# A change to a kernel

A Trainium2 kernel in raw Bass. Each change is traced through the code before it is run; then its result is given, and at the end why.

## The inputs

From the reference program:

~~~python
D_MODEL = 1024
BATCH = 1
SEQ = 256
DEPTH = 1
PLE_DIM = 256
SGU_CHUNK = 128
SGU_GROUPS = 8
SGU_WIDTH = D_MODEL
SGU_GROUP_DIM = SGU_WIDTH // SGU_GROUPS
ATT_HEADS = 16
HEAD_DIM = 64
ATT_WIDTH = ATT_HEADS * HEAD_DIM
MOBA_BLOCK = 256
MOBA_TOPK = 3
Q_CHUNK = 64
REL_BUCKETS = 32
REL_MAX_DIST = 1024
D_FF = 4 * D_MODEL
EPS = 1e-6
SPLITS = (SGU_WIDTH, SGU_WIDTH, ATT_WIDTH, ATT_WIDTH, ATT_WIDTH, D_MODEL, D_MODEL)
IN_COLS = sum(SPLITS)
_gather_blocks = jax.vmap(jax.vmap(lambda blocks, idx: blocks[idx]))
SSD_HEAD_DIM = 64
D_SSD = D_MODEL
SSD_HEADS = D_SSD // SSD_HEAD_DIM
SSD_GROUPS = 2
SSD_STATE = 128
CONV_K = 4
SSD_CHUNK = 128
CONV_CH = D_SSD + 2 * SSD_GROUPS * SSD_STATE
ATTN_HEAD_DIM = 64
D_ATTN = D_MODEL
ATTN_Q_HEADS = D_ATTN // ATTN_HEAD_DIM
ATTN_KV_HEADS = 2
Q_PER_KV = ATTN_Q_HEADS // ATTN_KV_HEADS
D_KV = ATTN_KV_HEADS * ATTN_HEAD_DIM
WINDOW = 128
ATTN_SCALE = ATTN_HEAD_DIM ** -0.5
D_MIX = D_SSD + D_ATTN
MOE_GROUPS = 8
TOP_K = 2
def setup_inputs(seed=0):
    out = dict(first_inputs(seed))
    for name, value in second_inputs(seed + 1).items():
        if name != "x":
            out[name + "_2"] = value
    return out
def setup_inputs(seed=0):
    import zlib
    import numpy as np
    out = dict(_drawn_inputs(seed))
    spreads = {}
    factors = {'ln_v_g': 3.988,
     'ln_v_b': 6.666,
     'norm_ple_g': 5.083,
     'conv_b_2': 2.727,
     'd_skip_2': 6.491,
     'ssd_norm_2': 3.778,
     'attn_sinks_2': 5.111,
     'attn_norm_2': 2.793,
     'norm_ffn_2': 4.178,
     'norm_final_2': 2.818}
    for name, (base, spread) in spreads.items():
        noise = np.random.default_rng([zlib.crc32(name.encode()), seed]).standard_normal(out[name].shape)
        drawn = base * np.exp(spread * noise) if base else spread * noise
        out[name] = __import__('jax').numpy.asarray(drawn.astype(out[name].dtype))
    for name, factor in factors.items():
        out[name] = (out[name] * factor).astype(out[name].dtype)
    return out
~~~

## The kernel

This version passes the check below. Parts that the changes do not touch are left out, as marked.

~~~python
from contextlib import ExitStack
import math
import numpy as np
import concourse.bass as bass
from concourse import mybir
F32 = mybir.dt.float32
F32R = mybir.dt.float32r
I32 = mybir.dt.int32
ALU = mybir.AluOpType
ACT = mybir.ActivationFunctionType
AX_X = mybir.AxisListType.X
P = 128
D = 1024
S = 256
MT = S // P
KT = D // P
HEADS, DH = 16, 64
GROUPS = 8
BUCKETS = 32
D_FF = 4096
FT = D_FF // P
LINE = 512
# ... lines 23 to 30 left out
EARLY = 26
# ... lines 32 to 47 left out
ROWS = {}
# ... lines 49 to 60 left out
def program(nc, x_in, p_in, norm_mix_g, w_in, w_sgu, b_sgu, ln_v_g, ln_v_b, rel_bias, w_out, norm_ffn_g,
            w_ff1, w_ff2, norm_ple_g, w_ple_gate, w_ple_proj, norm_final_g, norm_mix_2, w_in_2, conv_w,
            conv_b, dt_bias, a_log, d_skip, ssd_norm, attn_sinks, attn_norm, w_out_2, norm_ffn_2,
            w_router_group, w_router_expert, w_gate, w_up, w_down, norm_final, bucket_of_line, out):
    line_dram = nc.dram_tensor("bias_line", (HEADS, LINE), F32).ap()
# ... lines 66 to 82 left out
    with ExitStack() as ctx:
        def sb(name, shape, dt=F32):
            return ctx.enter_context(nc.sbuf_tensor(name, shape, dt))
        def sem(name):
            return ctx.enter_context(nc.semaphore(name))
        def in_turn(*phases):
            made = []
            for n, phase in enumerate(phases):
                with ExitStack() as place:
                    owner = ctx if n == len(phases) - 1 else place
                    made += [owner.enter_context(nc.sbuf_tensor(*one_of)) for one_of in phase]
            return made
        raw, w_split, h_lo, slots = in_turn(
            [("raw", [P, RAW, HALF], F32), ("w_split", [P, 2, 2, 2 * HALF], F32R), ("h_lo", [P, KT, S], F32R)],
            [("slots", [P, 6, 4096], F32)])
        h_hi, heT, pick_r, pick_g, put, gates_seen, hT = in_turn(
            [("h_hi", [P, KT, S], F32R)],
            [("heT", [P, 4, P], F32), ("pick", [P, MT, 4, SLOTS], F32R), ("pick_g", [P, MT, 4, SLOTS], F32),
             ("put", [P, MT, P], F32R), ("gates_seen", [P, S], F32)],
            [("hT", [P, KT, S], F32)])
        hid_hi, hid_lo, _, merged_lo, t_hi, t_lo, xeT, _, h_e, y_lo, y_hi, areas = in_turn(
            [("hid_hi", [P, FT, S], F32R), ("hid_lo", [P, FT, S], F32R)],
            [("below_merged", [P, 9, 2048], F32), ("merged_lo", [P, KT, S], F32R)],
# ... lines 106 to 114 stand in the diff
        above = sb("above", [P, P])
        ones = sb("ones", [P, P])
        one = sb("one", [P, 2])
        ffn_scale, mix_scale, neg_mix = sb("ffn_scale", [P, MT]), sb("mix_scale", [P, MT]), sb("neg_mix", [P, MT])
        att_scale = sb("att_scale", [P, MT])
        window = sb("window", [P, S])
        table = sb("table", [BUCKETS + 1, HEADS])
        stats = sb("stats", [P, 16])
        peak = sb("peak", [P, 4, 2])
        head_sum = sb("head_sum", [P, 4, 4])
        sink_e = sb("sink_e", [P, 4, 2])
        heads4 = sb("heads4", [P, 4, HEADS])
        neg_sink = sb("neg_sink", [P, HEADS])
        dtw_hi, dtw_lo = sb("dtw_hi", [P, KT, HEADS], F32R), sb("dtw_lo", [P, KT, HEADS], F32R)
        dts_all = sb("dts_all", [P, 16 * MT * HEADS])
        dtw = dts_all[:, 0:KT * HEADS].rearrange("p (k h) -> p k h", k=KT)
        iota = sb("iota", [P, SLOTS])
        count_i = sb("count_i", [P, NE + 1], I32)
        iota_i = count_i[:, 0:SLOTS]
        def area(n, k=1):
            return areas[:, n:n + k, :].rearrange("p a n -> p (a n)")
        def rows_area(n):
            return area(n).rearrange("p (m c) -> p m c", m=MT)
        def cols_area(n, tiles=KT):
            return area(n, tiles * S // 2048).rearrange("p (k t) -> p k t", k=tiles)
# ... lines 140 to 143 left out
        b_row = area(5)[:, 1024:2048].rearrange("p (g t) -> p g t", g=GROUPS)
        softT_flat = softT[:, :, :].rearrange("p b n -> p (b n)")
        bias = area(7, 2).rearrange("p (h j) -> p h j", h=HEADS)
        w_s = area(7)[:, 0:1024].rearrange("p (g s) -> p g s", g=GROUPS)
        w_sT = area(7)[:, 1024:2048].rearrange("p (g s) -> p g s", g=GROUPS)
        small_rows, final_rows = area(5)[0:NROWS, 0:P], area(5)[0:KT, P:2 * P]
        ln_vecs = rows_area(4)
        hid = area(9)
        final_g = area(8)[:, 0:D]
        xg = rows_area(7)
        p_rows = area(8)[:, 1024:1536].rearrange("p (m c) -> p m c", m=MT)
# ... lines 155 to 157 left out
        q2T, xraw, xc, sz = (cols_area(0), area(1, 2)[:, 0:CT * (S + TAPS - 1)].rearrange("p (c t) -> p c t", c=CT),
                             area(3, 2)[:, 0:CT * S].rearrange("p (c t) -> p c t", c=CT), rows_area(5))
        scale_row = area(6)[:, 0:S]
        xtok, xdt, y, att = rows_area(6), rows_area(7), rows_area(8), rows_area(9)
        k2T = area(4)[:, 1024:1536].rearrange("p (g t) -> p g t", g=2)
        v2 = area(4)[:, 1536:1792].rearrange("p (m c) -> p m c", m=MT)
        b_tok = area(4)[:, 1792:2048].rearrange("p (g n) -> p g n", g=2)
        dt_cols = area(3)[0:HEADS, 0:S]
# ... lines 166 to 172 stand in the diff
        routerw = area(4)[:, 512:512 + KT * (EG + NE)].rearrange("p (k n) -> p k n", k=KT)
        pick = pick_r[:, :, :, :].bitcast(F32)
        gate_of_slot = stats[:, 12:13]
        logits = area(3)[:, 0:144].rearrange("p (m e) -> p m e", m=MT)
        one_hot = area(3)[:, 1100:1100 + 768].rearrange("p (n m e) -> p n m e", n=6, m=MT)
        marks, above_b, ones_b = (area(3)[:, 1100 + 128 * n:1100 + 128 * n + 64].bitcast(mybir.dt.bfloat16) for n in range(3))
        marks = marks.rearrange("p (m e) -> p m e", m=MT)
        def routing(at, *dims):
# ... lines 181 to 183 left out
            return area(3)[:, at:at + n].rearrange(spec, m=MT, **dict(zip(letters, dims)))
        tops, below, firsts, chosen = routing(144, 9), routing(162, 9, EG), routing(306, 9), routing(324, 9, EG)
        rest, tops2, below2, firsts2, chosen2 = (routing(468, 9, EG), routing(612, 9), routing(630, 9, EG), routing(774, 9),
                                                 routing(792, 9, EG))
        steps, from_top, step_exp, group_exp = routing(936, EG), routing(952, EG), routing(968, EG), routing(984, EG)
# ... lines 189 to 196 stand in the diff
        landed = [sem(f"half_landed{s}") for s in range(RAW)]
        w_rounded, w_ready = sem("w_rounded"), sem("w_ready")
        panel_done, emptied_a, emptied_d = sem("panel_done"), sem("emptied_by_scalar"), sem("emptied_by_vector")
        consts_made, ws_masked = sem("consts_made"), sem("ws_masked")
# ... lines 201 to 204 left out
        squares, mean_ready, root_ready, rstd_ready = sem("squares"), sem("mean_ready"), sem("root_ready"), sem("rstd_ready")
        xn_a, xn_d, turned, hT_a, hT_d = sem("xn_by_scalar"), sem("xn_by_vector"), sem("turned"), sem("hT_by_scalar"), sem("hT_by_vector")
# ... lines 207 to 222 left out
        diag_made, diag_taken, xde_ready, state_made, state_ready, off_made = (sem("diag_made"), sem("diag_taken"), sem("xde_ready"),
                                                                               sem("state_made"), sem("state_ready"), sem("off_made"))
        y_gated = sem("y_gated")
        t_made, t_rounded, t_ready, routed, route_max, route_exp, marks_ready, ranks_made, marks_done = (
# ... lines 227 to 232 stand in the diff
        gate_kept, flags_made = sem("gate_kept"), sem("flags_made")
        inverse_ready = sem("inverse_ready")
        z_ready = sem("z_ready")
        b_turned, b_ready, off_taken, att_added = (sem("b_turned"), sem("b_ready"), sem("off_taken"), sem("att_added"))
# ... lines 237 to 265 left out
        def parts(p):
            k, n = shape(p)
            n += P if PANELS[p][0] == "kv2" else 0
            return [w_split[:, 1 - p % 2, i, 0:k * n].rearrange("p (k n) -> p k n", k=k) for i in range(2)]
        def expert_panel(w, e, odd):
# ... lines 271 to 276 stand in the diff
        def turns_before(t):
            return 4 * (t - (t > T_MERGED))
        BESIDE_2 = (("xbc", 1), ("xbc", 2), ("z", 0), ("z", 1))
        FIRST, SECOND = pair_of(AT["z", 0]), pair_of(AT["z", 1])
        X_MLP, X_PLE, X_OUT1, X_MIX2, X_MOE = 4, 8, 10, 14, 18
# ... lines 282 to 298 left out
        def load_rows(eng, names):
            for name in names:
                first, n = ROWS[name]
                src = row_sources[name]
                to = final_rows if name == "norm_final_g" else small_rows[first:first + n]
                if name == "norm_final_g":
                    src = norm_final_g.rearrange("(c p) -> c p", p=P)
                elif name == "conv_w":
# ... lines 307 to 316 left out
        def _(sp):
            sp.dma_start(x[:, :, :], x_in[0].rearrange("(m p) c -> p m c", p=P)).then_inc(x_loaded, 16)
            for q in range(2 * NP):
                p, (kind, j) = q // 2, PANELS[q // 2]
                k = shape(p)[0] // 2
                if q >= RAW:
                    sp.wait_ge(w_ready, q - RAW + 1)
                sp.dma_start(loaded(q),
                             panel_source(kind, j)[:, k * (q % 2):k * (q % 2) + k, :]).then_inc(landed[q % RAW], 16)
                if q == 0:
# ... lines 327 to 333 stand in the diff
                    sp.dma_start(ln_vecs[:, 1, :], ln_v_b.to_broadcast([P, D])).then_inc(ln_loaded, 16)
                    sp.dma_start(b_row.rearrange("p g t -> p (g t)"),
                                 b_sgu.rearrange("a g t -> a (g t)").to_broadcast([P, D])).then_inc(ln_loaded, 16)
                if q == 11:
# ... lines 338 to 348 stand in the diff
                    for e in range(2):
                        if isinstance(i, int) and (w, i) == ("gate", 0):
                            sp.wait_ge(turned, turns_before(T_SSD) + 4)
                        elif isinstance(i, int) and (w, i, e) == ("up", 0, 0):
                            sp.wait_ge(w_ready, 2 * NP)
                        elif isinstance(i, int) and (w, i, e) in (("up", 0, 1), ("down", 0, 0)):
                            sp.wait_ge(panel_done, NP - 1)
                        elif isinstance(i, int) and (w, i) in (("down", 0), ("gate", 1)):
                            sp.wait_ge(panel_done, NP)
                        cond = {} if beyond is None else {"cond": tokens[e] > beyond}
                        sp.dma_start(expert_panel(w, e, odd)[:, part, :],
                                     weights[0, 2 * pair + e].rearrange("(p k) n -> p k n", p=P)[:, part, :],
                                     **cond).then_inc(pair_landed["odd_gate" if w == "gate" and odd else w, half], 16)
            def tokens_of(pair, e):
                return sp.value_load(count_i[0:1, bass.ds(2 * pair + e, 1)], min_val=0, max_val=S)
# ... lines 364 to 370 stand in the diff
                for i in (EARLY + 1, EARLY + 2):
                    next_load("up", i)
                    next_load("gate", i + 1)
                    next_load("down", i)
                next_load("up", EARLY + 3)
                next_load("down", EARLY + 3)
                for i in range(EARLY + 4, PAIRS - 1):
                    next_load("gate", i)
                    next_load("up", i)
                    next_load("down", i)
                for w in ("gate", "up", "down"):
                    next_load(w, PAIRS - 1)
# ... lines 383 to 388 stand in the diff
            with sp.If(fullest > SLOTS):
                with sp.Fori(1, PASSES) as r:
                    for w in ("gate", "up", "down"):
                        load(w, r * PAIRS, 0, 0, r * SLOTS)
                    load("gate", r * PAIRS + 1, 1, 1, r * SLOTS)
                    rest_of_pass(r * PAIRS, r * SLOTS)
            for n in range(2 * MT):
                m, part = n // 2, slice(512 * (n % 2), 512 * (n % 2) + 512)
                sp.wait_ge(out_ready, n + 1)
                sp.dma_start(out[0, P * m:P * m + P, part], xn[:, m, part]).then_inc(out_stored, 16)
            sp.wait_ge(out_stored, 32 * MT)
        @block.gpsimd
        def _(pool):
            link = linker(pool, pool_step)
            for made in (ident[:, :], window[:, :]):
# ... lines 404 to 406 left out
            nc.gpsimd.affine_select(out=ident[:, :], in_=ident[:, :], compare_op=ALU.not_equal, fill=1.0, base=0,
# ... lines 408 to 422 left out
            pool.dma_start(line_dram, soft[0:HEADS, :, :].rearrange("p a b -> p (a b)")[:, 0:LINE]).then_inc(line_stored, 16)
            pool.wait_ge(line_stored, 16)
            pool.wait_ge(sgu_mixed, 4)
            pool.dma_start(bias, bass.AP(line_dram.tensor, 0, [[1, P], [LINE, HEADS], [1, S]])).then_inc(bias_loaded, 16)
# ... lines 427 to 436 left out
            pool.wait_ge(turned, turns_before(T_MIX2) + 4)
# ... lines 438 to 454 left out
            for half in range(2):
                pool.wait_ge(x_ready, X_OUT1 + 2 * half + 2)
                for m in range(MT):
# ... lines 458 to 460 left out
                    nc.gpsimd.tensor_tensor(to, row, gain, ALU.mult).then_inc(t_made, 1)
# ... lines 462 to 465 left out
        def _(act):
            link = linker(act, act_step)
            act_ = nc.scalar.activation
            def sum_squares(src, n, squared, first=0):
                for i in range(D // n):
                    part = slice(n * i, n * i + n)
                    last = act_(squared[:, 0, part], src[:, 0, part], ACT.Square,
                                accum_out=stats[:, first + i:first + i + 1])
                last.then_inc(squares, 1)
# ... lines 475 to 487 left out
            def turn(t, places=range(4)):
                _, gain = TURNS[t]
                for b in places:
                    act.wait_ge(turned, turns_before(t) + b + 1)
                    for k in (2 * b, 2 * b + 1):
                        psum = turn_bank(t, b)[:, S * (k % 2):S * (k % 2) + S]
                        last = act_((hT if t == T_FFN2 else h_hi)[:, k, :], psum, ACT.Copy, scale=col(gain, k) if gain else 1.0)
                    last.then_inc(hT_a, 1)
            def split(*halves):
                for q in halves:
# ... lines 498 to 566 left out
            def round_merged(n, first, last_one, groups):
                act.wait_ge(merged, n)
                act_(merged_hi[:, first:last_one, :], sgbT[:, first:last_one, :], ACT.Copy, scale=0.5).then_inc(hT_a, groups)
            def head_turned(n):
# ... lines 571 to 573 left out
                act_(softT[:, n % 2, :], banks[6 + n % 2][:, 0:384], ACT.Copy).then_inc(softT_ready, 1)
# ... lines 575 to 680 left out
            act.wait_ge(heads_loaded, 64)
# ... lines 682 to 740 left out
            act_(rows_area(0)[:, 0, :], att[:, 0, :], ACT.Square, accum_out=stats[:, 0:1]).then_inc(squares, 1)
# ... lines 742 to 759 left out
            last.then_inc(squares, 1)
# ... lines 761 to 777 left out
            last.then_inc(squares, 1)
            norm(T_FFN2, MT)
            act.wait_ge(rstd_ready, norms[0])
            for m in range(MT):
                act.wait_ge(t_made, 3 + m)
# ... lines 783 to 787 left out
            def gather(couple, half, bank=0):
                act.wait_ge(gathered, 4 * couple + 2 * half + 1)
                act_(xeT[:, 4 * half:4 * half + 2].rearrange("p k o s -> p (k o s)"), banks[bank][:, :], ACT.Copy).then_inc(xe_a, 1)
            def experts(couple, odd, first=False, last=False):
                i = 2 * couple + odd
                closing = odd and last
                act.wait_ge(gated, 2 * i + 2)
                act_(h_e[:, :], banks[2][:, :], ACT.Silu).then_inc(silu_ready, 1)
                if odd and not last:
                    gather(couple + 1, 0)
                act.wait_ge(he_turned, i + 1)
                act_(heT[:, :, :].rearrange("p c s -> p (c s)"), banks[2][:, :], ACT.Copy).then_inc(heT_ready, 1)
                act.wait_ge(put_turned, i + 1)
                if not first:
                    act.wait_ge(ye_d, i)
                act_(gates_seen[:, :], banks[3][:, 0:S], ACT.Copy, accum_out=gate_of_slot).then_inc(gate_kept, 1)
                if odd and not last:
                    gather(couple + 1, 1)
                act.wait_ge(gate_kept, i + 1)
                for half in range(2):
                    if closing and half == 0:
                        act.wait_ge(half_downed, couple + 1)
                    else:
                        act.wait_ge(downed, 2 * i + 2)
                    act_(y_hi[:, 512 * half:512 * half + 512], banks[half][:, :], ACT.Copy, scale=gate_of_slot).then_inc(ye_a, 1)
# ... lines 813 to 838 left out
            act_(xn[:, 0, 512:], banks[5][:, :], ACT.Square, accum_out=stats[:, 2:3]).then_inc(squares, 1)
            norm(None, MT)
        @block.tensor
        def _(pe):
            mm, turn_tile = nc.tensor.matmul, nc.tensor.transpose
# ... lines 844 to 847 left out
            def turn(t, places=range(4)):
                src, _ = TURNS[t]
                for b in places:
                    for k in (2 * b, 2 * b + 1):
                        for m in range(MT):
                            at = S * (k % 2) + P * m
                            last = turn_tile(turn_bank(t, b)[:, at:at + P], src[:, m, P * k:P * k + P], ident[:, :])
                    last.then_inc(turned, 1)
            def hT_ready(t, k=KT - 1):
                pe.wait_ge(hT_d, 4 * t + k // 2 + 1)
            def product(psum, a, a_at, b, b_at, start, stop, shared=False):
                for n, (i, j) in enumerate(((0, 0), (0, 1), (1, 0))):
                    last = mm(psum, a[i][a_at], b[j][b_at], start=(start and n == 0), stop=(stop and n == 2),
# ... lines 861 to 906 left out
            def score_pair(j):
# ... lines 908 to 910 left out
                for e in range(2):
                    mm(banks[4 + e][:, P:384], qT[rows[e], j, P:S], kT[rows[e], j, :], start=True, stop=True)
                for e in range(2):
                    mm(banks[4 + e][:, 0:P], qT[rows[e], j, 0:P], kT[rows[e], j, 0:P], start=True, stop=True).then_inc(scored, 1)
            def turn_pair(j):
                if j:
                    pe.wait_ge(heads_kept, 2 * j)
                for e in range(2):
                    pe.wait_ge(inverse_ready, 2 * j + e + 1)
                    for c in range(3):
                        n = 3 * e + c
                        last = turn_tile(banks[6 + n // 4][:, P * (n % 4):P * (n % 4) + P], soft[:, e, P * c:P * c + P], ident[:, :])
                        if n in (3, 5):
                            last.then_inc(probs_turned, 1)
            def values_pair(j):
                pe.wait_ge(softT_ready, 2 * j + 2)
                for m, tokens in ((0, slice(0, S)), (1, slice(P, S))):
                    for e in range(2):
                        last = mm(banks[7][DH * e:DH * e + DH, S + tokens.start:2 * S], va[:, m, DH * (2 * j + e):DH * (2 * j + e) + DH],
# ... lines 930 to 932 left out
            def turn_probs(n):
# ... lines 934 to 936 left out
                for c in range(3):
                    last = turn_tile(banks[6 + n % 2][:, P * c:P * c + P], soft[:, n % 2, P * c:P * c + P], ident[:, :])
                last.then_inc(probs_turned, 1)
            def values(n, v, c0):
                pe.wait_ge(softT_ready, n + 1)
                bank, b = banks[6 + n % 2], n % 2
                mm(bank[:, 384:448], softT[:, b, 256:384], v[:, 0, c0:c0 + DH], start=True, stop=True)
                mm(bank[:, 448:512], softT[:, b, 0:128], v[:, 0, c0:c0 + DH], start=True, stop=False)
                mm(bank[:, 448:512], softT[:, b, 128:256], v[:, 1, c0:c0 + DH], start=False, stop=True).then_inc(heads_out, 1)
# ... lines 946 to 949 left out
            pe.wait_ge(rows_loaded, 16 * len(ROWS))
            turn_tile(banks[4][:, 0:NROWS], small_rows, ident[0:NROWS, 0:NROWS])
            turn_tile(banks[4][:, NROWS:NROWS + KT], final_rows, ident[0:KT, 0:KT]).then_inc(rows_turned, 1)
            turn(T_MIX, (1, 2))
# ... lines 954 to 961 stand in the diff
            pe.wait_ge(ws_masked, 1)
            for g in range(GROUPS):
                last = turn_tile(banks[6 + g // 4][:, P * (g % 4):P * (g % 4) + P], w_s[:, g, :], ident[:, :])
            last.then_inc(ws_turned, 1)
# ... lines 966 to 971 left out
            for i in range(4):
                for g in (2 * i, 2 * i + 1):
                    for m in range(MT):
                        at = S * (g % 2) + P * m
                        last = mm(banks[4 + i][:, at:at + P], v_rows[:, m, P * g:P * g + P], w_sT[:, g, :], start=True, stop=True)
# ... lines 977 to 1010 left out
            for j in range(8):
                p = AT["ff2", j]
                if j == 3:
                    pe.wait_ge(p_loaded, 16)
                    for k in range(2):
                        for m in range(MT):
                            last = turn_tile(banks[0][:, S * k + P * m:S * k + P * m + P], p_rows[:, m, P * k:P * k + P], ident[:, :])
# ... lines 1018 to 1068 left out
            for m in range(MT):
                last = mm(banks[5][:, P * m:P * m + P], mix_scale[:, m:m + 1].to_broadcast([P, P]), ident[:, :], start=True, stop=True)
# ... lines 1071 to 1073 left out
            for m in range(MT):
                last = turn_tile(banks[4][:, S + HEADS * m:S + HEADS * m + HEADS], dt_cols[:, P * m:P * m + P],
                                 ident[0:HEADS, 0:HEADS])
# ... lines 1077 to 1095 left out
            mm(banks[7][:, 32:48], ones[:, :], a[:, 0, :], start=True, stop=True).then_inc(sums_made, 1)
            banks_empty(p)
            def score_pair_2(j):
# ... lines 1099 to 1102 left out
                for e in range(2):
                    mm(banks[4 + e][:, S:384], q2T[rows[e], j, 0:P], k2T[rows[e], j // 4, 0:P], start=True, stop=True)\
# ... lines 1105 to 1121 left out
            def project_out(j, first, last_one, quarters=range(4), fresh=None):
                p = AT["wo2", j]
                for k in (k for c in quarters for k in (2 * c, 2 * c + 1)):
# ... lines 1125 to 1128 left out
                    for m in range(MT):
                        ins = product(banks[4 + 2 * m + j % 2][:, :], h, (every, k, slice(P * m, P * m + P)),
                                      parts(p), (every, k, every), first and k == 0, last_one and k == KT - 1)
# ... lines 1132 to 1135 left out
            for m in range(MT):
                for g in range(SSD_G):
                    last = mm(banks[5][:, 256 * m + P * g:256 * m + P * g + P], xc[:, 8 + g, P * m:P * m + P],
# ... lines 1139 to 1143 left out
            for b in range(4):
# ... lines 1145 to 1148 left out
                for c in range(4):
                    last = turn_tile(x_turn_bank(b)[:, P * c:P * c + P], xc[:, 4 * half + c, P * m:P * m + P], ident[:, :])
# ... lines 1151 to 1156 left out
            for g in range(SSD_G):
                last = turn_tile(banks[5][:, P * g:P * g + P], xc[:, 8 + g, 0:P], ident[:, :])
            last.then_inc(b_turned, 1)
            def diagonal(m):
# ... lines 1161 to 1163 left out
                for n in range(HEADS):
                    if n % 4 == 0:
                        pe.wait_ge(decay_ready, 4 * m + n // 4 + 1)
                    last = mm(banks[SECOND + n // 8][:, DH * (n % 8):DH * (n % 8) + DH], decay[:, n, :],
                              xdt[:, m, DH * n:DH * n + DH], start=True, stop=True)
                last.then_inc(diag_made, 1)
            def segments(*places):
                for n in places:
# ... lines 1172 to 1174 left out
                    for i in range(4):
                        last = mm(banks[FIRST + n % 2][:, P * i:P * i + P], a[:, m, 4 * q + i:4 * q + i + 1].to_broadcast([P, P]),
# ... lines 1177 to 1189 left out
            for g in range(SSD_G):
                last = mm(banks[FIRST + g][:, :], b_tok[:, g, :], xde[:, 512 * g:512 * g + 512], start=True, stop=True)
# ... lines 1192 to 1196 left out
            for g in range(SSD_G):
                last = mm(banks[SECOND + g][:, :], xc[:, 10 + g, P:S], state[:, 512 * g:512 * g + 512], start=True, stop=True)
# ... lines 1199 to 1211 left out
            turn(T_FFN2, (0, 1))
            project_out(1, True, True, (2, 3))
            pe.wait_ge(router_loaded, 32)
            def route(half):
                pe.wait_ge(hT_d, 4 * T_FFN2 + half + 1)
                pe.wait_ge(hT_a, 4 * T_FFN2 + half + 1)
                for m in range(MT):
                    for k in range(4 * half, 4 * half + 4):
                        last = mm(banks[m][:, 0:72], hT[:, k, P * m:P * m + P], routerw[:, k, :], start=(k == 0), stop=(k == KT - 1))
                return last
            route(0)
            pe.wait_ge(x_ready, X_MIX2)
# ... lines 1224 to 1230 stand in the diff
            mm(ranks[:, 0:NE], above_b, marks[:, 0, :], start=True, stop=True)
            mm(ranks[:, NE:2 * NE], ones_b, marks[:, 0, :], start=True, stop=False)
            mm(ranks[:, NE:2 * NE], above_b, marks[:, 1, :], start=False, stop=True)
            mm(ranks[:, 2 * NE:3 * NE], ones_b, marks[:, 0, :], start=True, stop=False)
            mm(ranks[:, 2 * NE:3 * NE], ones_b, marks[:, 1, :], start=False, stop=True).then_inc(ranks_made, 1)
            def gather(couple, half, first_bank=0):
                for b in range(2):
                    for k in range(4 * half + 2 * b, 4 * half + 2 * b + 2):
                        for m in range(MT):
                            for t in (t_hi, t_lo):
                                last = mm(banks[first_bank + b][:, S * (k % 2):S * (k % 2) + S], t[:, m, P * k:P * k + P],
# ... lines 1242 to 1245 left out
            def scatter_half(half, m, closing=False):
                for y in (y_hi, y_lo):
                    last = mm(banks[4 + 2 * m + half][:, :], put[:, m, :], y[:, 512 * half:512 * half + 512],
# ... lines 1249 to 1255 left out
            def last_scatter(final):
# ... lines 1257 to 1260 left out
                    last = scatter_half(0, m, True)
                last.then_inc(half_scattered, 1)
                pe.wait_ge(ye_a, 4 * final + 4)
                pe.wait_ge(ye_d, 2 * final + 2)
# ... lines 1265 to 1271 stand in the diff
                for w, bank, done in (("gate", banks[2], gated), ("up", banks[3], upped)):
                    if w == "up" and not first_one:
                        pe.wait_ge(put_ready, i)
# ... lines 1275 to 1285 stand in the diff
                    pe.wait_ge(ye_a, 2 * i)
                    pe.wait_ge(ye_d, i)
                if odd and not last_one:
                    pe.wait_ge(picked, couple + 2)
                    gather(couple + 1, 0)
                if not odd and not first_one:
                    scatter()
                pe.wait_ge(he_ready, i + 1)
                for c in range(4):
                    last = turn_tile(banks[2][:, P * c:P * c + P], h_e[:, :].rearrange("s (p c) -> s c p", c=4)[:, c, :], ident[:, :])
                last.then_inc(he_turned, 1)
                pe.wait_ge(picked_g, couple + 1)
                for m in range(MT):
                    last = turn_tile(banks[3][:, P * m:P * m + P], pick_g[:, m, 2 * odd:2 * odd + 2, :].rearrange("p e s -> p (e s)"),
                                     ident[:, :])
                last.then_inc(put_turned, 1)
                if odd and not last_one:
                    pe.wait_ge(xe_a, 2 * couple + 3)
                    pe.wait_ge(xe_d, 2 * couple + 3)
                    gather(couple + 1, 1)
                if odd:
                    scatter()
                pe.wait_ge(heT_ready, i + 1)
                if odd and not last_one:
                    pe.wait_ge(xe_a, 2 * couple + 4)
                    pe.wait_ge(xe_d, 2 * couple + 4)
                pe.wait_ge(pair_landed["down", 0], 32 * (i + 1))
                def down(c, half):
                    for e in range(2):
                        last = mm(banks[half][SLOTS * e:SLOTS * e + SLOTS, :], heT[:, c, SLOTS * e:SLOTS * e + SLOTS],
                                  expert_panel("down", e, odd)[:, c, 512 * half:512 * half + 512],
                                  start=(c == 0), stop=(c == 3))
                    return last
                for half in range(2):
                    down(0, half)
                down(1, 0)
                down(1, 1).then_inc(downed, 1)
                pe.wait_ge(pair_landed["down", 1], 32 * (i + 1))
                if odd and last_one:
                    for half in range(2):
                        down(2, half)
                        if half == 0:
                            down(3, 0).then_inc(half_downed, PAIRS // 2)
                        else:
                            down(3, 1).then_inc(downed, 1)
                else:
                    for half in range(2):
                        down(2, half)
                    down(3, 0)
                    down(3, 1).then_inc(downed, 1)
            def start_pass(first):
                pe.wait_ge(picked, first + 1)
                gather(first, 0)
# ... lines 1339 to 1345 stand in the diff
                    experts(first + j, 1)
                final = first + (PAIRS // 2 - 1)
                experts(final, 0)
                experts(final, 1, last_one=True)
                last_scatter(final)
# ... lines 1351 to 1357 left out
            with pe.If(fullest > SLOTS):
                with pe.Fori(1, PASSES) as r:
# ... lines 1360 to 1362 left out
        def _(dve):
# ... lines 1364 to 1367 left out
            def sum_squares(src, n, squared, first=1):
                for i in range(D // n):
                    part = slice(n * i, n * i + n)
                    last = nc.vector.tensor_tensor_reduce(squared[:, 1, part], src[:, 1, part], src[:, 1, part], 1.0, 0.0,
                                                          ALU.mult, ALU.add, stats[:, first + i:first + i + 1])
                link(last)
            def rstd(n_stats, width, in_halves=False):
                norms[0] += 1
                dve.wait_ge(squares, norms[0])
# ... lines 1377 to 1382 left out
            def turn(t, places=range(4)):
                _, gain = TURNS[t]
                for b in places:
                    if t == T_FFN2:
                        dve.wait_ge(turned, turns_before(t) + b + 1)
                    else:
                        dve.wait_ge(hT_a, 4 * t + b + 1)
                    for k in (2 * b, 2 * b + 1):
                        psum = turn_bank(t, b)[:, S * (k % 2):S * (k % 2) + S]
                        if t == T_FFN2:
                            last = ts(hT[:, k, :], psum, col(gain, k), None, ALU.mult)
                        elif gain:
# ... lines 1395 to 1398 left out
            def split(*halves):
                for q in halves:
# ... lines 1401 to 1418 left out
            def empty(kind, j):
                p = AT[kind, j]
                dve.wait_ge(panel_done, p + 1)
                for b, engine in enumerate(EMPTIED_BY[kind]):
# ... lines 1423 to 1429 left out
                    elif kind == "va":
                        ins = copy(va[:, b, half], bank[:, :])
                    elif kind == "wo":
                        ins = tt(x[:, b, half], bank[:, :], x[:, b, half], ALU.add)
                    elif kind == "kv2":
                        ins = tt(k2T, bank[:, :].rearrange("p (g t) -> p g t", g=2),
                                 scale_row.unsqueeze(1).to_broadcast([P, 2, S]), ALU.mult)
                    elif kind == "xbc":
# ... lines 1438 to 1441 left out
            def head_scores(n):
# ... lines 1443 to 1449 left out
                if n >= HEADS:
                    for part, m, to in ((slice(0, S), 1, 0), (slice(S, 384), 0, 1)):
                        last = nc.vector.tensor_tensor_reduce(soft[:, b, part], bank[:, part], mask if m else own, neg_mix[:, m:m + 1],
# ... lines 1453 to 1455 left out
                tt(soft[:, b, late], bank[:, late], mask, ALU.add)
                tt(soft[:, b, early], bank[:, early], own, ALU.add).then_inc(scores_taken, 1)
                dve.wait_ge(scores_taken, n + 1)
                nc.vector.tensor_reduce(peak[:, n % 4, 0:1], soft[:, b, late], AX_X, ALU.max, negate=True)
                nc.vector.tensor_reduce(peak[:, n % 4, 1:2], soft[:, b, early], AX_X, ALU.max, negate=True).then_inc(peak_ready, 1)
            def head_norm(n):
# ... lines 1462 to 1464 left out
                ts(soft[:, b, late], soft[:, b, late], head_sum[:, n % 4, 2:3], None, ALU.mult)
                ts(soft[:, b, early], soft[:, b, early], head_sum[:, n % 4, 3:4], None, ALU.mult).then_inc(inverse_ready, 1)
# ... lines 1467 to 1476 left out
            def merge(first, last_one):
                dve.wait_ge(heads_kept, 2 * last_one)
                tiles = slice(first, last_one)
                tt(sgbT[:, tiles, :], sgbT[:, tiles, :], uT[:, tiles, :], ALU.add).then_inc(merged, 1)
            def split_merged(first, last_one, groups):
                dve.wait_ge(hT_a, 4 * T_MERGED + last_one // 2)
# ... lines 1483 to 1489 left out
            nc.vector.memset(table[BUCKETS:BUCKETS + 1, :], 1.0).then_inc(table_ones, 1)
# ... lines 1491 to 1508 left out
            copy(soft[0:HEADS, :, :].rearrange("p a b -> p (a b)")[:, 0:LINE], banks[5][0:HEADS, :]).then_inc(line_copied, 1)
# ... lines 1510 to 1524 left out
            dve.wait_ge(ln_loaded, 48)
# ... lines 1526 to 1632 left out
            dve.wait_ge(squares, norms[0])
# ... lines 1634 to 1663 left out
            dve.wait_ge(heads_loaded, 64)
# ... lines 1665 to 1738 left out
            def decays(n):
# ... lines 1740 to 1742 left out
                tt(part, part, cbm[:, m, q // 2:q // 2 + 1, :].to_broadcast([P, 4, P]), ALU.mult).then_inc(decay_ready, 1)
# ... lines 1744 to 1751 left out
            def gate(m):
# ... lines 1753 to 1777 left out
            dve.wait_ge(squares, norms[0])
# ... lines 1779 to 1873 left out
            def choose(couple, at_pair, first=False):
                if not first:
                    dve.wait_ge(gathered, 4 * couple)
                    dve.wait_ge(picked_g, couple)
                at = bass.ds(at_pair * 4, 4)
                tt(pick_r[:, :, :, :], slots4, place[:, :, at].unsqueeze(3).to_broadcast([P, MT, 4, SLOTS]), ALU.is_equal).then_inc(picked, 1)
            def choose_gates(couple, at_pair):
                at = bass.ds(at_pair * 4, 4)
                dve.wait_ge(picked, couple + 1)
                tt(pick_g[:, :, :, :], pick, one_hot[:, 3][:, :, at].unsqueeze(3).to_broadcast([P, MT, 4, SLOTS]), ALU.mult).then_inc(picked_g, 1)
            def gather(couple, half, bank=1):
                dve.wait_ge(gathered, 4 * couple + 2 * half + 2)
                copy(xeT[:, 4 * half + 2:4 * half + 4].rearrange("p k o s -> p (k o s)"), banks[bank][:, :]).then_inc(xe_d, 1)
            def experts(couple, at_pair, odd, first=False, last=False):
                i = 2 * couple + odd
                if not odd and not last:
                    choose(couple + 1, at_pair + 1)
                dve.wait_ge(silu_ready, i + 1)
                dve.wait_ge(upped, 2 * i + 2)
                tt(h_e[:, :], banks[3][:, :], h_e[:, :], ALU.mult).then_inc(he_ready, 1)
                if odd and not last:
                    gather(couple + 1, 0)
                    gather(couple + 1, 1)
                    dve.wait_ge(put_turned, i + 1)
                    choose_gates(couple + 1, at_pair + 1)
                dve.wait_ge(gate_kept, i + 1)
                if not first:
                    dve.wait_ge(scattered, i)
                ts(put[:, :, :].rearrange("p m t -> p (m t)"), banks[3][:, 0:S], 0.0, None, ALU.is_gt).then_inc(put_ready, 1)
                for half in range(2):
                    dve.wait_ge(ye_a, 2 * i + half + 1)
                    last_part = stt(y_lo[:, 512 * half:512 * half + 512], banks[half][:, :], gate_of_slot,
                                    y_hi[:, 512 * half:512 * half + 512].bitcast(F32), ALU.mult, ALU.subtract)
                    if odd and last and half == 0:
                        last_part.then_inc(half_rounded, PAIRS // 2)
                last_part.then_inc(ye_d, 1)
# ... lines 1910 to 1973 left out
~~~

## The check

Each version is built for the chip and then run in the instruction-level simulator with its race detector on. The run must end, and the outputs must be finite and agree with the reference within bounds. A version can fail by a data race, a semaphore race, a deadlock, NaN or inf, wrong values, a read of memory that it has not written, or a refusal by the build. The simulator fills memory that was never written with NaN and refuses most reads of bytes that still belong to an earlier tile.

## Change 1, to the kernel above

~~~diff
--- before.py
+++ after.py
@@ -106,9 +106,9 @@
             [("t_hi", [P, MT, D], F32R), ("t_lo", [P, MT, D], F32R), ("xeT", [P, KT, 2, P], F32),
              ("routing", [P, 2048 + 512], F32), ("h_e", [P, FE], F32), ("y_lo", [P, D], F32R), ("y_hi", [P, D], F32R)],
             [("areas", [P, 10, 2048], F32)])
-        x = sb("x", [P, MT, D])
-        soft = sb("soft", [P, 2, 384])
-        softT = sb("softT", [P, 2, 384])
+        x, soft, softT, cbm_all, up_ahead = in_turn(
+            [("x", [P, MT, D], F32), ("soft", [P, 2, 384], F32), ("softT", [P, 2, 384], F32), ("cbm_all", [P, 512], F32)],
+            [("up_ahead", [P, 2, 2048], F32)])
         cols = sb("cols", [P, NROWS + KT])
         ident = sb("ident", [P, P])
         upper = sb("upper", [P, P])
@@ -166,7 +166,7 @@
         decay = area(1).rearrange("p (h l) -> p h l", h=HEADS)
         state = area(2)[:, 0:1024]
         xde = area(2)[:, 1024:2048]
-        cbm = sb("cbm_all", [P, 512])[:, :].rearrange("p (m g l) -> p m g l", m=MT, g=2)
+        cbm = cbm_all[:, :].rearrange("p (m g l) -> p m g l", m=MT, g=2)
         dts = dts_all[:, :].rearrange("p (n m h) -> p n m h", n=16, m=MT)
         t_all = rows_area(1)
         gains = rows_area(5)
@@ -189,8 +189,7 @@
         gate_sum, gate_one, gate_two = routing(1000, 1), routing(1002, 1), routing(1004, EG)
         banks = [ctx.enter_context(nc.psum_tensor(f"bank{b}", [P, 512], F32)) for b in range(8)]
         x_loaded, p_loaded, rows_loaded, ws_loaded = sem("x_loaded"), sem("p_loaded"), sem("rows_loaded"), sem("ws_loaded")
-        ln_loaded, table_loaded, bucket_loaded, heads_loaded = (sem("ln_loaded"), sem("table_loaded"),
-                                                                sem("bucket_loaded"), sem("heads_loaded"))
+        ln_loaded, table_loaded, heads_loaded = sem("ln_loaded"), sem("table_loaded"), sem("heads_loaded")
         dtw_loaded, router_loaded, line_stored, bias_loaded = (sem("dtw_loaded"), sem("router_loaded"),
                                                                sem("line_stored"), sem("bias_loaded"))
         gains_loaded, out_stored = sem("gains_loaded"), sem("out_stored")
@@ -227,6 +226,7 @@
             sem("t_made"), sem("t_rounded"), sem("t_ready"), sem("routed"), sem("route_max"), sem("route_exp"), sem("marks_ready"), sem("ranks_made"), sem("marks_done"))
         pair_landed = {(w, half): sem(f"{w}_{half}_landed") for w in ("gate", "odd_gate", "up", "down")
                        for half in range(2)}
+        up_ahead_landed = sem("up_ahead_landed")
         picked, gathered, xe_a, xe_d = sem("picked"), sem("gathered"), sem("xe_by_scalar"), sem("xe_by_vector")
         gated, upped, silu_ready, he_ready = sem("gated"), sem("upped"), sem("silu_ready"), sem("he_ready")
         he_turned, heT_ready, put_turned, put_ready = sem("he_turned"), sem("heT_ready"), sem("put_turned"), sem("put_ready")
@@ -271,6 +271,9 @@
             s = {"up": 0, "down": 2, "gate": 4}[w] + e
             place = area(6 + 2 * e, 2) if w == "gate" and not odd else slots[:, s, :]
             return place.rearrange("p (k n) -> p k n", k=4 if w == "down" else 8)
+        ahead_rows = up_ahead[:, :, :].rearrange("p e (k n) -> p e k n", k=4)
+        def rows_of(w, e, odd, k, ahead):
+            return ahead_rows[:, e, k, :] if ahead and w == "up" and k < 4 else expert_panel(w, e, odd)[:, k, :]
         TURNS = [(xn, "norm_mix_g"), (None, None), (x, "norm_ffn_g"), (x, "norm_ple_g"),
                  (x, "norm_mix_2"), (att, "attn_norm"), (y, "ssd_norm"), (x, "norm_ffn_2")]
         T_MIX, T_MERGED, T_FFN, T_PLE, T_MIX2, T_ATT, T_SSD, T_FFN2 = range(8)
@@ -327,7 +330,7 @@
                     load_rows(sp, ("norm_mix_2", "conv_w", "conv_b", "ssd_norm", "attn_norm", "norm_ffn_2"))
                 if q == 1:
                     sp.dma_start(table[0:BUCKETS, :], rel_bias).then_inc(table_loaded, 16)
-                    sp.dma_start(area(6)[0:BUCKETS + 1, 0:LINE], bucket_of_line).then_inc(bucket_loaded, 16)
+                    sp.dma_start(area(6)[0:BUCKETS + 1, 0:LINE], bucket_of_line).then_inc(table_loaded, 16)
                     sp.dma_start(w_s, w_sgu[0].rearrange("g t s -> t g s")).then_inc(ws_loaded, 16)
                 if q == 3:
                     sp.dma_start(ln_vecs[:, 0, :], ln_v_g.to_broadcast([P, D])).then_inc(ln_loaded, 16)
@@ -338,11 +341,11 @@
                     for n, v in enumerate((dt_bias, a_log, d_skip, attn_sinks)):
                         sp.dma_start(heads4[:, n, :], v.to_broadcast([P, HEADS])).then_inc(heads_loaded, 16)
                     sp.dma_start(dtw[:, :, :], columns(w_in_2, 2560, HEADS)).then_inc(dtw_loaded, 16)
-            def load(w, i, pair, odd, beyond):
+            def load(w, i, pair, odd, beyond, halves=range(2)):
                 weights, used = {"gate": (w_gate, gated), "up": (w_up, upped), "down": (w_down, downed)}[w]
                 tokens = [None if beyond is None else tokens_of(pair, e) for e in range(2)]
                 rows = 2 if w == "down" else 4
-                for half in range(2):
+                for half in halves:
                     if not isinstance(i, int) or (w == "gate" and i > 1) or (w != "gate" and i > 0):
                         sp.wait_ge(used, 2 * i - (3 if w == "gate" else 1) + half)
                     part = slice(rows * half, rows * half + rows)
@@ -364,7 +367,12 @@
             def rest_of_pass(first, beyond):
                 def next_load(w, i):
                     load(w, first + i, i, i % 2, beyond)
-                with sp.Fori(0, EARLY // 2) as j:
+                if isinstance(first, int) and first == 0:
+                    for w, i, halves in (("gate", 2, (0, 1)), ("up", 1, (1,)), ("down", 1, (0, 1))):
+                        load(w, i, i, i % 2, beyond, halves)
+                    for w, i in (("gate", 3), ("up", 2), ("down", 2)):
+                        load(w, i, i, i % 2, beyond)
+                with sp.Fori(1 if isinstance(first, int) and first == 0 else 0, EARLY // 2) as j:
                     for n in (0, 1):
                         for w, ahead in (("gate", 2), ("up", 1), ("down", 1)):
                             load(w, 2 * j + n + ahead + first, 2 * j + n + ahead, (n + ahead) % 2, beyond)
@@ -383,6 +391,13 @@
             for w in ("gate", "up", "down"):
                 load(w, 0, 0, 0, None)
             load("gate", 1, 1, 1, None)
+            for e in (1, 0):
+                if e == 0:
+                    sp.wait_ge(turned, turns_before(T_FFN2) + 5)
+                    sp.wait_ge(t_made, 4)
+                    sp.wait_ge(squares, 8)
+                sp.dma_start(ahead_rows[:, e], w_up[0, 2 + e].rearrange("(p k) n -> p k n", p=P)[:, 0:4, :])\
+                    .then_inc(up_ahead_landed, 16)
             sp.wait_ge(marks_done, 1)
             fullest = sp.value_load(count_i[0:1, NE:NE + 1], min_val=0, max_val=S)
             rest_of_pass(0, 0)
@@ -954,8 +969,7 @@
             pe.wait_ge(cols_ready, 1)
             turn(T_MIX, (3,))
             whole("v", 0, T_MIX)
-            pe.wait_ge(table_loaded, 16)
-            pe.wait_ge(bucket_loaded, 16)
+            pe.wait_ge(table_loaded, 32)
             pe.wait_ge(table_ones, 1)
             mm(banks[5][0:HEADS, 0:LINE], table[:, :], area(6)[0:BUCKETS + 1, 0:LINE], start=True, stop=True)\
                 .then_inc(line_ready, 1)
@@ -1224,7 +1238,8 @@
             turn(T_FFN2, (2, 3))
             route(1).then_inc(routed, 1)
             for b in range(4):
-                mm(banks[4 + b][:, :], ident[:, :], x[:, b // 2, 512 * (b % 2):512 * (b % 2) + 512], start=True, stop=False)
+                last = mm(banks[4 + b][:, :], ident[:, :], x[:, b // 2, 512 * (b % 2):512 * (b % 2) + 512], start=True, stop=False)
+            last.then_inc(turned, 1)
             pe.wait_ge(marks_ready, 1)
             pe.wait_ge(flags_made, 2)
             ranks = banks[3]
@@ -1265,7 +1280,7 @@
                 for m in range(MT):
                     last = scatter_half(1, m, True)
                 last.then_inc(scattered, 1)
-            def experts(couple, odd, first_one=False, last_one=False):
+            def experts(couple, odd, first_one=False, last_one=False, ahead=False):
                 i = 2 * couple + odd
                 pe.wait_ge(xe_a, 2 * couple + 2)
                 pe.wait_ge(xe_d, 2 * couple + 2)
@@ -1275,11 +1290,15 @@
                     for k in range(KT):
                         if k % 4 == 0 and w == "gate":
                             pe.wait_ge(pair_landed["odd_gate" if odd else w, k // 4], 32 * (couple + 1))
-                        elif k % 4 == 0:
-                            pe.wait_ge(pair_landed[w, k // 4], 32 * (i + 1))
+                        elif k == 0 and ahead:
+                            pe.wait_ge(up_ahead_landed, 32)
+                        elif k == 0:
+                            pe.wait_ge(pair_landed[w, 0], 32 if isinstance(i, int) and i == 0 else 32 * i)
+                        elif k == 4:
+                            pe.wait_ge(pair_landed[w, 1], 32 * (i + 1))
                         for e in range(2):
                             last = mm(bank[SLOTS * e:SLOTS * e + SLOTS, :], xeT[:, k, odd, SLOTS * e:SLOTS * e + SLOTS],
-                                      expert_panel(w, e, odd)[:, k, :], start=(k == 0), stop=(k == KT - 1))
+                                      rows_of(w, e, odd, k, ahead), start=(k == 0), stop=(k == KT - 1))
                         if k % 4 == 3:
                             last.then_inc(done, 1)
                 if not first_one:
@@ -1339,7 +1358,7 @@
                 pe.wait_ge(marks_done, 1)
                 gather(first, 1, 2)
                 experts(first, 0, first_one=True)
-                experts(first, 1)
+                experts(first, 1, ahead=isinstance(first, int))
             def rest_of_pass(first):
                 with pe.Fori(1, PAIRS // 2 - 1) as j:
                     experts(first + j, 0)
~~~

### Trace

1. Inventory.
- `x, soft, softT, cbm_all` become phase one of an `in_turn`, and `up_ahead` [P, 2, 2048] becomes phase two.
- `cbm` now views `cbm_all`.
- `bucket_loaded` goes and its increment moves to `table_loaded`, which PE now waits for at 32.
- `up_ahead_landed` is added.
- `ahead_rows` and `rows_of` are new.
- `load` takes `halves`.
- The j=0 trip of `rest_of_pass` is unrolled for pass 0, and its loop then starts at 1.
- SP issues two early DMAs into `up_ahead`.
- The fourth seed matmul increments `turned`.
- PE `experts` takes `ahead` and has new thresholds on `pair_landed["up", 0]`.
- `start_pass` sets `ahead` for an integer first.

2. Bytes. Per partition, x is 2·1024·4 = 8192, soft and softT are 3072 each, and cbm_all is 2048, so the sum is 16384. `up_ahead` is 2·2048·4 = 16384. Plane e=0 is exactly x. Plane e=1 is exactly soft, softT and cbm_all. Tensors allocated later start past both phases. cbm_all existed before, so nothing grows. Five names are unpacked from five tensors. One semaphore goes and one comes.

3. Does the merged `table_loaded` leave an ambiguous wait? Its increments are 16 from `rel_bias` and 16 from `bucket_of_line`. An intermediate 16 could mix engines of both DMAs, since the Trainium skill says only the full count proves landing. PE waits for 32, the full total. No other wait on either name is printed, and the diff changes no left-out one.

4. Shapes and source. `ahead_rows[:, e]` is [P, 4, 512]. The source `w_up[0, 2 + e]` with rows 0:4 is experts 2 and 3, which is pair 1. `expert_panel("up", ...)` splits 4096 floats as 8 by 512, so k 0..3 match. Both are F32, as is `xeT`, so the matmul operands stay legal. The reader is `experts(first, 1, ahead=True)`, whose i = 1. It waits for `up_ahead_landed` 32, which is both DMAs.

5. Is plane e=1 free when SP writes it? SP has passed the loads of `down` 0 and `gate` 1, which wait for `panel_done, NP`. That is PE's last wo2 panel, `project_out(1, True, True, (2, 3))`.
- PE reads soft in `turn_probs` and softT in `values`, before that in its own order.
- PE waits for `inverse_ready` in the printed `turn_pair`, and for `softT_ready` in `values`. These cover the DVE and ACT writers.
- cbm is last read in `decays`, which increments `decay_ready`. `diagonal` waits for `4 * m + n // 4 + 1`, so all eight are observed before the SSD product.
- A later scratch use of `soft` or `softT_flat` could stand only in left-out lines. None is printed.

6. Is plane e=0 free? SP waits for `turned` at turns_before(7) + 5.
- turns_before(7) = 4·(7−1) = 24. T_FFN2's four places bring it to 28, and the seed matmul makes it 29.
- The fourth seed matmul is the last PE reader of x, and matmuls complete in order. The earlier transposes of x are therefore covered too.
- GpSimd reads rows for `t_made` over 2 halves × MT = 4 instructions. Count 4 is the total, and ACT's own waits for 3 and 4 agree.

7. ACT reads of x for the squares, and DVE's if it has any here. ACT increments `squares` once per norm. The norms are mix, ffn, ple, final, mix2, att, ssd and ffn2, so ffn2 is number 8. The last printed `last.then_inc(squares, 1)` before `norm(T_FFN2, MT)` fits.
   DVE is harder: if it squares x here, `sum_squares` ends in `link(last)`, and SP does not wait for that. What covers it? `route(1)` waits for `hT_d` at 4·T_FFN2 + 2 before the seed. That is DVE's second group of this turn. A DVE square placed before that group is ordered through PE to `turned`. The placement, if there is such a square, is in left-out lines 1779 to 1873. The x of such a square is complete at X_MIX2, before PE's `turn(T_FFN2, (2, 3))`, so the natural place is ahead of the group, but this is not shown.

8. Does x have readers after the seed? The residual lives in banks 4..7. The printed closing square reads `banks[5]` into `xn`, and `out` is stored from `xn`. No later x read is printed.

9. Could the new SP wait deadlock? Turned 29, t_made 4 and squares 8 depend on panels and router data. Panel loads are issued earlier on SP. The seed comes before PE's `marks_ready` wait and needs nothing issued by SP afterwards. The next SP wait is `marks_done`, later in any case. The other printed waits on `turned` are at most 28, and none can be met wrongly by the extra increment, which follows all transposes of `turn` on PE.

10. Unrolled trip. The old j=0 trip issued gate 2, up 1, down 1, gate 3, up 2, down 2, and the new order is identical. With integer i the special waits match only i = 0 or gate 1, so none fires.
- Reuse waits: gate 2 half 0 waits gated 1; up 1 half 1 waits upped 2; down 1 waits downed 1 then 2; gate 3 waits gated 3; up 2 waits upped 3.
- These equal the loop's values.
- The loop from j=1 to 12 ends at gate 27, up 26 and down 26. `next_load("up", EARLY + 1)` continues at 27.
- A later pass has a register `first`, so it keeps start 0 and both halves.

11. Count of `pair_landed["up", 0]`. Pair 0 gives 32, pair 1 gives nothing, and pair 2 brings 64.
- PE: i=0 waits 32, i=1 uses the other semaphore, and i=2 waits 64.
- A middle i=10 has loads 0 and 2..10, ten of them, 320 = 32·10.
- The last pair also waits 32·i. In a second pass i=PAIRS follows PAIRS−1 earlier loads plus itself, 32·PAIRS.
- `["up", 1]` keeps 32·(i+1): pair 1 half 1 gives 64.

12. Overwriting slots. Slot rows 0..3 of `up` hold pair 0 until up 2 half 0, which waits for upped 3. Pair 0's reads ended at upped 1. If the conditional DMA is skipped, the slot still holds finite weights. The ahead DMA is unconditional, so `up_ahead` is always written, and a pair without tokens multiplies zero columns.

13. Weighing. Counts, shapes, byte overlay and loop split all close on printed lines. The riskiest access is the DMA onto x. `turned` 29, `t_made` 4 and `squares` 8 cover PE, GpSimd and ACT, and `hT_d` before the seed covers DVE if any squares of its own precede that group. A left-out scratch use of soft or x would give a data race, which is the main alternative. The forecast is a pass.

Verdict before the run: it passes the check (chance of passing: 77 in 100).

### Result

The version passed the check. It also gave the right result on a Trainium2 chip.

## Why change 1 passed

A near version failed with a semaphore race:

~~~text
SemaphoreRace: PE (I-8515) waits for semaphore $214 up_0_landed >= 32, which can be met by SP (I-264) (incremented it to 16), SP (I-266) (incremented it to 32) and also by SP (I-287) (incremented it to 48), SP (I-291) (incremented it to 64): on hardware the wait may pass after either.
~~~

From that version to this one (the hunks that bear on the fault; 3 others are left out):

~~~diff
--- before.py
+++ after.py
@@ -228,4 +227,5 @@
         pair_landed = {(w, half): sem(f"{w}_{half}_landed") for w in ("gate", "odd_gate", "up", "down")
                        for half in range(2)}
+        up_ahead_landed = sem("up_ahead_landed")
         picked, gathered, xe_a, xe_d = sem("picked"), sem("gathered"), sem("xe_by_scalar"), sem("xe_by_vector")
         gated, upped, silu_ready, he_ready = sem("gated"), sem("upped"), sem("silu_ready"), sem("he_ready")
@@ -398,5 +398,5 @@
                     sp.wait_ge(squares, 8)
                 sp.dma_start(ahead_rows[:, e], w_up[0, 2 + e].rearrange("(p k) n -> p k n", p=P)[:, 0:4, :])\
-                    .then_inc(pair_landed["up", 0], 16)
+                    .then_inc(up_ahead_landed, 16)
             sp.wait_ge(marks_done, 1)
             fullest = sp.value_load(count_i[0:1, NE:NE + 1], min_val=0, max_val=S)
@@ -1292,6 +1291,10 @@
                         if k % 4 == 0 and w == "gate":
                             pe.wait_ge(pair_landed["odd_gate" if odd else w, k // 4], 32 * (couple + 1))
-                        elif k % 4 == 0:
-                            pe.wait_ge(pair_landed[w, k // 4], 32 * (i + 1))
+                        elif k == 0 and ahead:
+                            pe.wait_ge(up_ahead_landed, 32)
+                        elif k == 0:
+                            pe.wait_ge(pair_landed[w, 0], 32 if isinstance(i, int) and i == 0 else 32 * i)
+                        elif k == 4:
+                            pe.wait_ge(pair_landed[w, 1], 32 * (i + 1))
                         for e in range(2):
                             last = mm(bank[SLOTS * e:SLOTS * e + SLOTS, :], xeT[:, k, odd, SLOTS * e:SLOTS * e + SLOTS],
~~~

The easiest place to break is PE's first wait on `pair_landed["up", 0]` for 32, the two loads of pair 0. The two early DMAs into `ahead_rows` sit behind waits on `turned`, `t_made` and `squares`, or behind none of their own for e = 1. None of these waits shows that PE has passed that wait, or that pair 0's two loads have landed.

In the near version both DMAs ended in `.then_inc(pair_landed["up", 0], 16)`. The message says so: `up_0_landed >= 32` can be met by I-264 and I-266 (16, 32) and also by I-287 and I-291 (48, 64). These are likely pair 0's loads and the two early DMAs. PE could then read slots whose data had not landed.

Here the early DMAs increment `up_ahead_landed`, and only `elif k == 0 and ahead` waits for it, at its full total of 32. The next increment of `up_0_landed` is pair 2's. Its load first waits for `upped` 3, which PE reaches only after the 32 wait. From pair 2 on, `32 * i` matches the loads issued, since pair 1 adds nothing: 64 at i = 2. The rule comes from the message, and the Trainium skill's DMA page gives the same arithmetic for two DMAs that share a semaphore. The `table_loaded` merge likely frees a semaphore for the new name; this was not run.

The trace in hindsight. The forecast was right. Steps 11 and 12 decide it: the totals 32, 64 and 320 recount correctly, and `upped` 3 orders pair 2's increment after pair 0's reads. The trace never asked whether the early DMAs could meet the 32 wait, and step 13 ranked the overlay on x above it. Steps 5, 7 and 8 rested on left-out lines: later scratch use of `soft`, the placement of any DVE squares, later readers of x. The passing run settles those for what the simulator executed. The chip run gave the right result, which does not by itself prove the ordering.

To carry over. When DMAs are issued earlier than before, check for each semaphore they increment whether an older wait still pending could be met by them. If nothing orders them after it or after the increments that it counts, give them that order, let the wait take the full total of all of them, or give them their own semaphore and recount the later thresholds on the old one.
